# A change to a kernel

A Trainium2 kernel in raw Bass. Each change is traced through the code before it is run; then its result is given, and at the end why.

## The inputs

From the reference program:

~~~python
D_MODEL = 1024
BATCH = 1
SEQ = 256
DEPTH = 2
N_A = DEPTH // 2
N_B = DEPTH - N_A
CONV_W = 3
N_HEADS = 8
HEAD_DIM = D_MODEL // N_HEADS
BLOCK = 256
TOPK = 3
Q_CHUNK = 32
ROT_DIM = HEAD_DIM // 4
ROPE_THETA = 500000.0
MEM_LEN = 256
MEM_HEADS = 4
MEM_HEAD_DIM = D_MODEL // MEM_HEADS
D_FF = ((8 * D_MODEL + 3 * 256 - 1) // (3 * 256)) * 256
EPS = 1e-6
DEPTH_2 = 1
DN_HEADS = 8
DN_HEAD_DIM = 128
DN_WIDTH = DN_HEADS * DN_HEAD_DIM
CONV_K = 5
CHUNK = 64
MLA_HEADS = 8
Q_LORA = 512
KV_LORA = 256
NOPE_DIM = 128
ROPE_DIM = 64
V_DIM = 128
QK_DIM = NOPE_DIM + ROPE_DIM
MLA_WIDTH = MLA_HEADS * V_DIM
ROPE_THETA_2 = 10000.0
Q_BLOCK = 128
N_EXPERTS = 16
CAPACITY_FACTOR = 2
D_EXPERT = 1024
N_BRANCHES = 2
N_MOD = 6
IN_SPLITS = (3 * DN_WIDTH,
             DN_WIDTH,
             2 * DN_HEADS,
             2 * DN_HEADS,
             Q_LORA,
             KV_LORA,
             ROPE_DIM,
             N_BRANCHES * D_MODEL)
N_IN = sum(IN_SPLITS)
def setup_inputs(seed=0):
    out = dict(first_inputs(seed))
    for name, value in second_inputs(seed + 1).items():
        if name != "x":
            out[name + "_2"] = value
    return out
def setup_inputs(seed=0):
    import zlib
    import numpy as np
    out = dict(_drawn_inputs(seed))
    spreads = {}
    factors = {'norm_mem': 8.0,
     'norm_memkv': 8.0,
     'norm_ffn': 3.278,
     'norm_final': 2.714,
     'kv_norm': 8.0,
     'b_mod_2': 4.165,
     'g_mix_2': 5.612,
     'a_log_2': 2.745,
     'dn_o_gain_2': 8.0,
     'q_gain_2': 8.0,
     'w_uq_2': 3.131,
     'kv_gain_2': 8.0,
     'g_ffn_2': 5.005}
    for name, (base, spread) in spreads.items():
        noise = np.random.default_rng([zlib.crc32(name.encode()), seed]).standard_normal(out[name].shape)
        drawn = base * np.exp(spread * noise) if base else spread * noise
        out[name] = __import__('jax').numpy.asarray(drawn.astype(out[name].dtype))
    for name, factor in factors.items():
        out[name] = (out[name] * factor).astype(out[name].dtype)
    return out
~~~

## The kernel

This version passes the check below. Parts that the changes do not touch are left out, as marked.

~~~python
import math
import concourse.bass as bass
import numpy as np
from concourse import mybir
ALU = mybir.AluOpType
ACT = mybir.ActivationFunctionType
F32 = mybir.dt.float32
F32R = mybir.dt.float32r
I32 = mybir.dt.int32
AX_X = mybir.AxisListType.X
P = 128
EPS = 1e-6
RING = 4
# ... lines 14 to 16 left out
BANK = 512
SEQ = 256
D = 1024
KT = D // P
# ... lines 21 to 38 left out
class Queue:
    def __init__(self, sem, chain):
        self.sem, self.n, self.ops = sem, 0, []
        self.chain, self.links = chain, 0
    def do(self, fn, *after):
        self.n += 1
        def run(e):
            for sem, value in after:
                e.wait_ge(sem, value)
            fn(e).then_inc(self.sem, 1)
        self.ops.append(run)
        return (self.sem, self.n)
    def raw(self, fn):
        self.ops.append(fn)
class Chain:
    def __init__(self, e, sem, base):
        self.e, self.sem, self.base, self.k = e, sem, base, 0
    def link(self, ins):
        self.k += 1
        ins.then_inc(self.sem, 1)
        self.e.wait_ge(self.sem, self.base + self.k)
    def link_but_one(self, ins, last=False):
        self.k += 1
        ins.then_inc(self.sem, 1)
        if self.k > 1:
            self.e.wait_ge(self.sem, self.base + self.k - (0 if last else 1))
def build(nc, A, out):
    sbuf_at = {}
    top = [0]
    def place(name, shape, dt, offset=None):
        size = 4 * int(np.prod(shape[1:]))
        if offset is None:
            offset = top[0]
            top[0] += (size + 31) // 32 * 32
        sbuf_at[name] = offset
        return nc.alloc_sbuf_tensor_at(name, list(shape), dt, offset=BASE + offset)
    BASE = (nc.sbuf_base + 63) // 64 * 64
    S = {n: nc.alloc_semaphore(n) for n in (
# ... lines 77 to 79 left out
    raw_in = [nc.alloc_semaphore(f"raw_in{s}") for s in range(RING)]
# ... lines 81 to 86 left out
    G = bank[:4]
    X = bank[4:]
# ... lines 89 to 92 left out
    ident = place("ident", [P, P], F32)
# ... lines 94 to 108 left out
    F0 = top[0]
# ... lines 110 to 123 left out
    def finish(rows_done, rows):
        stored = nc.alloc_semaphore("stored")
# ... lines 126 to 155 left out
        (dst, src), = parts
# ... lines 157 to 161 left out
    def load_chunks(n, source, base, beside=None):
        def run(e):
            def one(c, u):
                slot = (base + u) % RING
                m = base + c
                e.wait_ge(S["chunk_used"], m + 1)
# ... lines 168 to 177 left out
    def hi_split(e, m, slot):
# ... lines 179 to 181 left out
        e.wait_ge(S["chunk_used"], m + 1)
        w = width_of(m)
        e.activation(whi[slot][:, 0:w], raw[slot][:, 0:w], ACT.Copy).then_inc(S["hi_ready"], 1)
    def lo_split(e, m, slot):
        e.wait_ge(S["hi_ready"], m + 1)
        e.wait_ge(S["chunk_used"], m + 1)
# ... lines 188 to 193 left out
    def gemm(n, source, pe_chunk, act_chunk=None, dve_chunk=None, ready=(), act_ready=(),
# ... lines 195 to 208 left out
        def run_pe(e):
            for sem, value in ready:
                if (sem, value) not in tiles_of:
                    e.wait_ge(sem, value)
            def one(c, u):
                slot = (base + u) % RING
                first = isinstance(c, int) and c == 0
# ... lines 216 to 223 left out
                pe_chunk(e, c, (u + b0) % RING, slot).then_inc(S["chunk_used"], 1)
# ... lines 225 to 233 left out
        def runner(split, chunk, waits, sem, evbase, links, chain):
            def run(e):
                def one(c, u):
                    splits(e, c, u, split)
                    if chunk is not None:
                        if isinstance(c, int) and c == 0:
                            for s_, v_ in waits:
                                e.wait_ge(s_, v_)
                        e.wait_ge(S["chunk_used"], RING + base + c + 1)
                        ch = Chain(e, chain[0], chain[1] + c * links)
                        chunk(e, c, (u + b0) % RING, ch).then_inc(sem, 1)
                        assert ch.k == links, (ch.k, links)
                if chunk is not None and n >= 2 * RING:
                    for s_, v_ in waits:
                        e.wait_ge(s_, v_)
# ... lines 249 to 261 left out
    def chunk_in_parts(source, parts, bk=None, act_chunk=None, dve_chunk=None, act_ready=(), dve_ready=(), dve_links=0, by_dve=False, split_at=0, beside=None, apart=False):
# ... lines 263 to 282 left out
        def run_last(e):
            parts[-1](e, bk, slot).then_inc(S["chunk_used"], 1)
        def run_act(e):
            for w in act_ready:
                e.wait_ge(*w)
            e.wait_ge(S["chunk_used"], RING + base + 1)
            act_chunk(e, 0, bk, None).then_inc(S["act_evac"], 1)
        def run_dve(e):
            for w in dve_ready:
                e.wait_ge(*w)
            e.wait_ge(S["chunk_used"], RING + base + 1)
# ... lines 294 to 297 left out
        for i, part in enumerate(parts[1:-1], 1):
# ... lines 299 to 323 left out
    def fm_chunk(bh, bl, width=256, kts=KT):
        fs = width // P
# ... lines 326 to 354 left out
    def fm_part(bh, bl, f, ks=range(KT), width=256):
        def part(e, u, slot):
# ... lines 357 to 363 left out
        return part
    def tm_part(bh, bl, t, ks=range(KT), width=256):
        def part(e, u, slot):
            xs = slice(t * P, (t + 1) * P)
# ... lines 368 to 374 left out
        return part
    def tm_pairs(bh, bl, pairs, width=256):
        def part(e, u, slot):
            for t, k in pairs:
                xs = slice(t * P, (t + 1) * P)
# ... lines 380 to 385 left out
        return part
# ... lines 387 to 389 left out
    def copy_tm(dst, width=256, first=0):
        return lambda e, c, u, ch: e.activation(
            dst[:, :, bass.ds(first + c * width, width)],
            G[u][:, 0:TT * width].rearrange("p (t n) -> p t n", t=TT), ACT.Copy)
    def add_tm(dst, width=256):
# ... lines 395 to 401 left out
    vat, r = {}, 0
    for n_, k_ in VROWS:
        vat[n_] = r
# ... lines 405 to 411 stand in the diff
    mix_in = nc.alloc_semaphore("first_gain_in")
    x_in = nc.alloc_semaphore("x_in")
    pos_in = nc.alloc_semaphore("positions_in")
    ang = place("ang", [P, 4, SEQ], F32, offset=sbuf_at["a_hi"] + 16384)
    pos_f = place("pos_f", [P, 2, SEQ], F32, offset=sbuf_at["a_hi"] + 20480)
    angles = place("angles", [P, 4, SEQ], F32, offset=sbuf_at["a_lo"] + 16384)
    pos_i = place("pos_i", [P, 2, SEQ], I32, offset=sbuf_at["a_lo"] + 20480)
# ... lines 419 to 422 left out
    def load_vectors(e):
        for n_, k_ in VROWS[1:]:
            src = A[n_]
            flat = src.rearrange(" ".join("abc"[:len(src.shape)]) + " -> (" + " ".join("abc"[:len(src.shape)]) + ")")
            e.dma_start(vrow[vat[n_]:vat[n_] + k_, 0, :], flat.rearrange("(k p) -> k p", p=P)).then_inc(misc, 16)
        w5 = A["conv_w_2"][0].rearrange("w (k p) -> (w k) p", p=P)
# ... lines 429 to 435 stand in the diff
    MISC = (misc, 16 * (len(VROWS) + 4))
    t_ones = pool.do(lambda e: e.memset(ones[:, :], 1.0))
    t_nh = pool.do(lambda e: e.memset(neg_half[:, :], -0.5))
    t = pool.do(lambda e: e.memset(eps[:, :], EPS))
    t_eps = pool.do(lambda e: e.memset(eps[:, 0:1], 128 * EPS), t)
    pool.do(lambda e: e.memset(ident[:, :], 0.0))
    t = pool.do(lambda e: e.memset(swap1[:, :], 0.0))
    t_id = pool.do(lambda e: e.affine_select(out=ident[:, :], in_=ident[:, :], compare_op=ALU.not_equal,
# ... lines 444 to 452 left out
    for n_ in range(4):
        dve.raw(lambda e, n_=n_: e.memset(small[:, 164 + n_:165 + n_], 0.0).then_inc(S["chunk_used"], 1))
    act.do(lambda e: e.activation(small[:, 160:161], neg_half[:, 0:1], ACT.Square), t_nh)
    for n_ in range(4):
        dve.raw(lambda e, n_=n_: e.memset(small[:, 179 + n_:180 + n_], 0.0).then_inc(S["act_evac"], 1))
        dve.raw(lambda e, n_=n_: e.memset(small[:, 168 + n_:169 + n_], 0.0).then_inc(S["dve_evac"], 1))
        dve.raw(lambda e, n_=n_: e.memset(small[:, 172 + n_:173 + n_], 0.0).then_inc(S["lo_ready"], 1))
    xfree = {0: None, 1: None, 2: None, 3: None}
# ... lines 461 to 463 left out
    def rstd_rows(src, ready, width, half=None, by_act=False):
# ... lines 465 to 467 left out
        a_ = dve.do(lambda e: e.tensor_tensor_reduce(
# ... lines 469 to 472 left out
        t = dve.do(lambda e: e.tensor_scalar(rs, ss, 1.0 / width, EPS, ALU.mult, ALU.add), a_, b_)
# ... lines 474 to 488 left out
    def turn_rows(src, ready, by_pair=None):
# ... lines 490 to 501 left out
    def split_features(toks, gain, free, into=None, behind=None):
# ... lines 503 to 631 left out
        tp = softmax(0, ts)
# ... lines 633 to 651 left out
        xfree[0] = xfree[1] = t_soft[heads - 1]
# ... lines 653 to 669 left out
    KEEP = F0 + 43072
    MW = D // 4
    cw = place("cw", [P, KT, 64], F32, offset=F0 + 41024)
    csil = place("csil", [P, KT], F32, offset=KEEP + 256)
    mrow = place("mrow", [P, MW], F32, offset=KEEP + 288)
    bcol = place("bcol", [P, 48], F32, offset=KEEP + 1312)
    bpair = place("bpair", [P, 16], F32, offset=KEEP + 1504)
    xgain, xbias = small[:, 140:148], small[:, 148:156]
    mod_used = nc.alloc_semaphore("mod_used")
    side_in = [nc.alloc_semaphore(f"mod_in{s}") for s in range(RING)]
# ... lines 680 to 682 left out
    def mod_load(v_, j):
        n_ = MOD_ORDER.index(v_)
        def load(e):
            if n_:
                e.wait_ge(mod_used, 4 * (n_ - 1) + j + 1)
            e.dma_start(side[j][:, :, :], A["w_mod_2"][0].rearrange("(k p) n -> p k n", p=P)
                        [:, 2 * j:2 * j + 2, v_ * D:(v_ + 1) * D]).then_inc(side_in[j], 16)
        return load
    def modulate(v_, j):
        n_ = MOD_ORDER.index(v_)
# ... lines 693 to 708 left out
                t = dve.do(lambda e: e.tensor_tensor(mrow[:, :], mrow[:, :], G[3][:, 0:MW], ALU.add), done, t_mod["row"])
# ... lines 710 to 712 left out
    mem_in = nc.alloc_semaphore("mem_in")
# ... lines 714 to 716 left out
    for t_ in range(TT):
# ... lines 718 to 721 left out
    def unread_identity(n):
        def run(e):
            e.wait_ge(*t_id)
            for _ in range(n):
                e.matmul(G[2][:, 0:P], ident[:, :], ident[:, :], start=True, stop=True)
        pe.raw(run)
    unread_identity(8)
    t = pe.do(lambda e: e.transpose(G[3][:, 0:16], vrow[0:16, 0, :], ident[0:16, 0:16]), (mix_in, 16), t_id)
# ... lines 730 to 738 left out
    for j in range(2):
        tp_ = pool.do(lambda e, j=j: e.tensor_copy(pos_f[:, j, :], pos_i[:, j, :]), (pos_in, 48))
        t = pool.do(lambda e, j=j: e.tensor_scalar(ang[:, 0, :], pos_f[:, j, :], invf[:, j:j + 1], None, ALU.mult), tp_, t)
        for q, shift in ((0, 0.25), (1, 0.0)):
# ... lines 743 to 745 left out
            for part, (a_, b_) in zip((TP1, TP2, TP3), ((0, 2), (2, 3), (3, 2))):
                t = pool.do(lambda e, p_=part, b_=b_: e.tensor_scalar(ang[:, b_, :], ang[:, 1, :], -p_, None, ALU.mult), t)
                t = pool.do(lambda e, a_=a_, b_=b_: e.tensor_tensor(ang[:, b_, :], ang[:, b_, :], ang[:, a_, :], ALU.add), t)
# ... lines 749 to 752 left out
    def copy_bc(first):
        return lambda e, c, u, ch: e.activation(bc_flat[:, (first + c) * BANK:(first + c + 1) * BANK], G[u][:, :], ACT.Copy)
    gemm(4, cols(W), fm_chunk(h_hi, h_lo), act_chunk=copy_bc(0), ready=[th])
    sp.raw(load_vectors)
    sp.raw(load_mem)
    V0 = X[0]
# ... lines 759 to 772 stand in the diff
    mem_rows = norm_rows(mem, [(mem_in, 16), th], by_act=True)
    gemm(4, cols(W, first=D), fm_chunk(h_hi, h_lo), act_chunk=copy_bc(4))
    t_bc = act_evacs()
    def conv_chunk(e, c, u, ch):
# ... lines 777 to 794 left out
    keys2 = [place("keys2a", [P, 6, SEQ], F32, offset=sbuf_at["a_lo"] + 16 * SEQ * 4),
             place("keys2b", [P, 2, SEQ], F32, offset=sbuf_at["a_hi"] + 16 * SEQ * 4)]
    t_memkv = split_features(turn_rows(xn, mem_rows), lambda k: col("norm_memkv", k), [t_vcol], into=h2)
    ev0 = st.evac_v
    gemm(4, cols(W, first=2 * D), fm_chunk(h_hi, h_lo), dve_chunk=conv_chunk, dve_links=9,
# ... lines 800 to 804 left out
    for j, (tab, n_) in enumerate(((rope1, ROT), (rope2, P))):
# ... lines 806 to 808 left out
    def mem_attention(l, features, into, key, vector):
# ... lines 810 to 812 left out
        if l == 0:
            gemm(2, cols(W, first=D), tm_chunk(*features), act_chunk=copy_tm(vv), act_ready=[x_ready])
        else:
            gemm(1, cols(W, first=D + 512), tm_chunk(*features), act_chunk=copy_tm(vv, first=512), act_ready=[x_ready],
# ... lines 817 to 828 left out
        to = attention(4, 2, 256 ** -0.5, score, vv, (pb0, pb1), ptb, [act_evacs(), dve_evacs()], free=[all_used()],
                       vector=vector)
# ... lines 831 to 871 left out
    down_bank = nc.alloc_semaphore("down_bank")
    down_n = {"n": 0}
    def down(n, source, beside, held):
# ... lines 875 to 878 left out
        def chunk(e, c, u, slot):
# ... lines 880 to 882 left out
            for kb in ([(kk, b) for b in DOWN_BANKS for kk in range(2)] if last else
                       [(kk, b) for kk in range(2) for b in DOWN_BANKS]):
                kk, b = kb
# ... lines 886 to 905 left out
    def gemm_straight(n, source, chunk, beside, held=0):
        base = st.n
        load_chunks(n, source, base, beside)
        def run_pe(e):
            for c in range(n):
                e.wait_ge(S["hi_ready"], base + c + 1)
                e.wait_ge(S["lo_ready"], RING + base + c + 1)
                chunk(e, c, c % RING, (base + c) % RING).then_inc(S["chunk_used"], 1)
# ... lines 914 to 921 left out
    def rope_fm(buf, tiles, tab, swap, rows, ready, tmp, first=0, between=None):
# ... lines 923 to 925 left out
        for j in range(n):
            kk = min(2, tiles - 2 * j)
# ... lines 928 to 987 left out
    to = attention(8, 1, 128 ** -0.5, score1, vv, (pb0, pb1), ptb, [t_q, t1, t_causal],
                   causal=causal, free=[all_used()], vector=0, beside={h: lambda: next(memory_side) for h in range(8)})
    gemm(4, cols(A["moba_w_o"][0]), tm_chunk(a_hi, a_lo), dve_chunk=add_tm(x), ready=[to])
    mem_attention(1, (h_hi, h_lo), h2, lambda k: keys2[k // 6][:, k % 6, :], 4)
    A0 = sbuf_at["a_hi"]
    XN = sbuf_at["xn"]
# ... lines 994 to 1002 left out
    gt_in, gfin_in = nc.alloc_semaphore("gt_in"), nc.alloc_semaphore("gfin_in")
    def load_late(e):
        for w in mem_done:
            e.wait_ge(*w)
        for j, v_ in enumerate((2, 5)):
            e.dma_start(gtb[:, j, :], A["b_mod_2"][:, v_ * D:(v_ + 1) * D].broadcast_to((P, D))).then_inc(gt_in, 16)
        e.dma_start(gfin[:, :], A["norm_final"].rearrange("(a d) -> a d", a=1).broadcast_to((P, D))).then_inc(gfin_in, 16)
        for j, nm in enumerate(("a_log_2", "dt_bias_2")):
            e.dma_start(dtb[:, j, :], A[nm].rearrange("a b c -> a (b c)").broadcast_to((P, 16))).then_inc(gfin_in, 16)
    def modulation_prepare():
        after = [all_used(), dve_evacs()]
        row = t_mod["row"]
        t0 = dve.do(lambda e: e.memset(mexp[:, :], 0.0), *after)
        for c in range(4):
            cs = slice(32 * c, 32 * c + 32)
            t1 = dve.do(lambda e, c=c, cs=cs: e.tensor_copy(mexp[cs, c * MW:(c + 1) * MW], mrow[cs, :]), t0, row)
        t = dve.do(lambda e: e.tensor_reduce(srow[:, :], ident[:, :].rearrange("p (c v) -> p v c", c=4), AX_X, ALU.add), t_id, *after)
        for j, v_ in enumerate((2, 5)):
            t2 = dve.do(lambda e, j=j, v_=v_: e.tensor_scalar(sel[:, j, :], ones[:, :], srow[:, v_:v_ + 1], None, ALU.mult), t)
        return row, t1, t2
    def modulation_rows(prepared):
# ... lines 1024 to 1032 stand in the diff
                mcol[:, j, :].rearrange("p (c h) -> p c h", h=2), src,
                bcol[:, 8 * v_:8 * v_ + 8].rearrange("p (c h) -> p c h", h=2), ALU.add), tp)
            if gain:
# ... lines 1036 to 1046 stand in the diff
            for hf in range(2):
                b = 1 + hf
                hs = slice(hf * BANK, (hf + 1) * BANK)
                tp = pe.do(lambda e, j=j, b=b, hs=hs: e.matmul(X[b][:, :], sel[:, j, :], mexp[:, hs], start=True, stop=True),
# ... lines 1051 to 1058 left out
    def gained(t_, hf, xs, tok):
        hs = slice(hf * BANK, (hf + 1) * BANK)
# ... lines 1061 to 1091 left out
    for hf in range(2):
# ... lines 1093 to 1100 left out
    for t_ in range(TT):
        t_x0 = dve.do(lambda e, t_=t_: e.tensor_scalar(x[:, t_, :], xn[:, t_, :], roots[:, t_:t_ + 1], None, ALU.mult), t_root1, th)
    Win = A["w_in_2"][0]
    S0 = sbuf_at["w_mod0"]
# ... lines 1105 to 1158 left out
    conv_silu = nc.alloc_semaphore("conv_silu")
# ... lines 1160 to 1214 left out
        return chunk_in_parts(cols(Win, first=C_Z + c * 256), [tm_part(h_hi, h_lo, t_, ks_) for t_ in range(TT) for ks_ in np.array_split(range(KT), pieces // 2)],
                              act_chunk=lambda e, c_, u, ch: e.activation(
                                  zs[:, :, c * 256:(c + 1) * 256], G[u][:, :].rearrange("p (t n) -> p t n", t=TT),
                                  ACT.Copy if c < 2 else ACT.Silu),
                              act_ready=[mod_done], bk=bk)
# ... lines 1220 to 1227 left out
        cs = slice(64 * b, 64 * b + 64)
        t_swap2 = half_swap(swap2[cs, cs], ROPE_2, t)
    gemm(3, cols(Win, first=C_CQ), fm_chunk(h_hi, h_lo), act_chunk=lat_evac, ready=[th], act_ready=[th, t_x0])
# ... lines 1231 to 1233 left out
        dst = slot[:, 0:KT * 96].rearrange("p (k n) -> p k n", k=KT)
# ... lines 1235 to 1251 left out
    for t_ in range(TT):
        tp = pe.do(lambda e, t_=t_: e.transpose(X[2][:, t_ * 96:t_ * 96 + 96], krab[:, t_ * P:(t_ + 1) * P], ident[0:96, 0:96]),
                   t_krab, xfree[2])
# ... lines 1255 to 1257 left out
    for j, (k0, k1) in enumerate(((0, 4), (4, 6))):
        tp = sums_done[j]
        t2 = dve.do(lambda e, j=j, n_=(k1 - k0) * P: e.tensor_scalar(rl[:, j, :], X[j][:, 0:SEQ], 1.0 / n_, EPS, ALU.mult, ALU.add), tp, th)
        xfree[j] = t2
        t3 = act.do(lambda e, j=j: e.activation(rl[:, j, :], rl[:, j, :], ACT.Sqrt), t2)
        t3 = dve.do(lambda e, j=j: e.reciprocal(rl[:, j, :], rl[:, j, :]), t3)
        for k in range(k0, k1):
            g_ = col("q_gain_2", k) if j == 0 else col("kv_gain_2", k - 4)
            t4 = dve.do(lambda e, j=j, k=k, g_=g_: e.scalar_tensor_tensor(
# ... lines 1267 to 1271 left out
    for t_ in range(TT):
        tp = pe.do(lambda e, t_=t_: e.transpose(X[3][:, t_ * P:(t_ + 1) * P], krT[:, t_, :, :].rearrange("p a n -> p (a n)"), ident[:, :]),
                   t_krT, xfree[3])
    t_krr = xfree[3] = act.do(lambda e: e.activation(krr[:, :], X[3][:, 0:SEQ], ACT.Copy), tp)
    conv[0].chunk(1)
    def uq_chunk(e, c, u, slot):
        e.wait_ge(*(xfree_at[c] if c < 2 else (S["act_evac"], ea_uq + c - 1)))
        w_hi, w_lo = (w[slot][:, 0:4 * 384].rearrange("p (k n) -> p k n", k=4) for w in (whi, wlo))
        pairs = [(G[u][:, hh * SEQ:(hh + 1) * SEQ], lambda w, k, hh=hh: w[:, k, 2 * P * hh:2 * P * hh + P]) for hh in range(2)]
        pairs.append((X[c % 2][:, 0:SEQ], lambda w, k: w[:, k, P:2 * P]))
        for dst, of in pairs:
# ... lines 1283 to 1292 left out
    rotated_in = [nc.alloc_semaphore(f"rotated_in{c}") for c in range(4)]
# ... lines 1294 to 1297 left out
        dst, v = uq_views(c, slot)
# ... lines 1299 to 1308 left out
    def ukv_chunk(e, c, u, slot):
        e.wait_ge(*(xfree_at[2 + c] if c < 2 else (S["act_evac"], ea_kv)))
        for hh in range(2):
            dst = G[u][:, hh * SEQ:(hh + 1) * SEQ]
            for k in range(2):
                a_ = k * BANK + hh * 256
# ... lines 1315 to 1318 left out
        for t_ in range(TT):
# ... lines 1320 to 1334 left out
        xfree[b] = t_ukv
# ... lines 1336 to 1339 left out
    tp = pe.do(lambda e: e.matmul(X[2][:, 0:SEQ], swap2[:, :], krr[:, :], start=True, stop=True), t_krr, t_swap2, xfree[2])
# ... lines 1341 to 1343 left out
        cs = slice(64 * b, 64 * b + 64)
        dve.do(lambda e, b=b, cs=cs: e.tensor_tensor(krz[b][cs, :], krr[cs, :], krt[cs, :], ALU.add), t, t_l)
# ... lines 1346 to 1360 left out
    for b in range(2):
        cs = slice(64 * b, 64 * b + 64)
        pool.do(lambda e, b=b, cs=cs: e.memset(blk[cs, cs], 1.0), t)
        pool.do(lambda e, b=b, cs=cs: e.memset(hal[cs, b, :], 1.0), t)
        t2 = pool.do(lambda e, b=b, cs=cs: e.memset(tri[cs, :, cs], 1.0), t)
        pool.do(lambda e, cs=cs: e.affine_select(out=id64[cs, :], in_=id64[cs, :], compare_op=ALU.not_equal,
                                                 fill=1.0, base=0, pattern=[[-1, CH]], channel_multiplier=1), t2)
        pool.do(lambda e, cs=cs: e.affine_select(out=tri[cs, 0, cs], in_=tri[cs, 0, cs], compare_op=ALU.is_ge,
                                                 fill=0.0, base=0, pattern=[[1, CH]], channel_multiplier=-1), t2)
        pool.do(lambda e, cs=cs: e.affine_select(out=tri[cs, 1, cs], in_=tri[cs, 1, cs], compare_op=ALU.is_ge,
                                                 fill=0.0, base=0, pattern=[[-1, CH]], channel_multiplier=1), t2)
# ... lines 1372 to 1376 left out
        for d_ in range(2):
            v_ = msk[cs, 0, d_, :].rearrange("p (n s) -> p n s", s=2)
# ... lines 1379 to 1382 left out
        for l in range(6):
            sz = 2 ** (l + 1)
            v_ = lev[cs, l, :].rearrange("p (n s) -> p n s", s=sz)
# ... lines 1386 to 1420 left out
        for t_ in range(TT):
# ... lines 1422 to 1770 left out
    def sig_tm(dst, func, first=0):
# ... lines 1772 to 1806 left out
    to = attention(8, 1, 192 ** -0.5, score2, vm, (pb0, pb1), ptb, [t_ukv, t_rope2, t_kz], free=[all_used()],
                   beside={"first": z_second, **{h: lambda h=h: beside_head(h) for h in range(1, 8)}},
                   behind={h: lambda h=h: behind_head(h) for h in (2, 4, 6, 7)})
# ... lines 1810 to 1812 left out
        gemm(1, cols(Win, first=col0 + c * 256), tm_chunk(h_hi, h_lo), act_chunk=sig_tm(dst, func, c * 256), act_ready=list(free))
# ... lines 1814 to 1884 left out
        for n_ in range(3):
# ... lines 1886 to 1904 left out
    def ga_part(c):
        pairs = [(t_, k) for t_ in range(TT) for k in range(KT)]
        return chunk_in_parts(cols(Win, first=C_G + c * 256), [tm_pairs(h_hi, h_lo, pairs[a_:b_]) for a_, b_ in ((0, 5), (5, 10), (10, 16))],
                              split_at=1 if c < 3 else None, act_chunk=lambda e, c_, u, ch: sig_tm(ga, ACT.Sigmoid, c * 256)(e, 0, u, ch), act_ready=group[0].done)
# ... lines 1909 to 1929 left out
    class OutNorm:
# ... lines 1931 to 1969 left out
        def features(self, j, bk, *free):
# ... lines 1971 to 1977 left out
            at = 8 * (1 - self.grp) + 2 * j
# ... lines 1979 to 2003 left out
        xfree[b] = xl[b][0]
# ... lines 2005 to 2010 left out
    def dn_part(e, dst, slot, ks, ts=range(TT)):
# ... lines 2012 to 2033 left out
    def unread_heads(n):
        b, waits = (dn_bank + 2) % RING, list(bank_free[(dn_bank + 2) % RING])
# ... lines 2036 to 2042 left out
        xfree[j] = onorm[1].features(j, X[j], xfree[j])
# ... lines 2044 to 2055 left out
        for kk in range(2):
# ... lines 2057 to 2063 left out
    def merged_features(c, t_in):
        tp = turn_columns(merged, c, X[c], t_in, xfree[c])
        x3 = X[c][:, :].rearrange("p (k t) -> p k t", k=2)
        dsl = slice(2 * c, 2 * c + 2)
        th = act.do(lambda e: e.activation(h_hi[:, dsl, :], x3, ACT.Copy), tp)
        tl = dve.do(lambda e: e.tensor_tensor(h_lo[:, dsl, :], x3, h_hi[:, dsl, :].bitcast(F32), ALU.subtract), th)
        xfree[c] = tl
# ... lines 2071 to 2074 left out
    rw_in = nc.alloc_semaphore("router_in")
    cE, m8, sm, iot = small[:, 64:80], small[0:N_EXP, 80:88], small[:, 88:96].rearrange("p (a t) -> p a t", a=4), small[:, 96:128]
    by_k = lambda v_: mcol[:, v_, :].rearrange("p (k a) -> p k a", a=1).broadcast_to((P, KT, N_EXP))
    zr = place("zr", [N_EXP, SEQ], F32, offset=sbuf_at["rope2"])
# ... lines 2079 to 2087 left out
        tp = pe.do(lambda e: e.matmul(X[3][:, 0:N_EXP], ones[:, :], aff[:, 0, 0, :], start=True, stop=True), t_b, xfree[3])
        xfree[3] = dve.do(lambda e: e.tensor_copy(cE, X[3][:, 0:N_EXP]), tp)
# ... lines 2090 to 2093 left out
    for c in range(1, 4):
        half = chunk_in_parts(cols(A["w_o_dn_2"][0], first=c * 256),
                              [lambda e, u, slot, c=c, t=t: dn_chunk(c, (t,))(e, 0, u, slot) for t in range(TT)],
                              dve_chunk=merge(c), dve_links=1, by_dve=True, split_at=0 if c < 3 else None)
        next(half)
# ... lines 2099 to 2102 left out
            t_cE = router_constant()
        for _ in half:
            pass
        t_merge[c] = dve_evacs()
# ... lines 2107 to 2119 stand in the diff
                yield "w_gate_2", x_, j
            for j in range(4):
                yield "w_up_2", x_, j
            if x_:
                for j in range(4):
# ... lines 2125 to 2134 stand in the diff
        e.dma_start(rw[:, :, :], A["w_router_2"][0].rearrange("(k p) n -> p k n", p=P)).then_inc(rw_in, 16)
        for n_ in range(3):
            load_expert(e, n_)
    sp.raw(early_experts)
    def next_experts(c):
        def run(e):
            if c == 2:
                e.wait_ge(*t_gated)
            for n_ in ((3, 4), (5,), (6,))[c]:
                load_expert(e, n_)
# ... lines 2145 to 2148 left out
    mk_ = place("mk_", [E, SEQ], F32, offset=sbuf_at["rope2"] + 1024)
    act.do(lambda e: e.activation(small[:, 177:178], neg_half[:, 0:1], ACT.Exp))
    def residual(c):
        def chunk(e, c_, u, ch):
            if c:
                e.wait_ge(S["dve_evac"], ev_r + c)
            cs = slice(c * 256, (c + 1) * 256)
# ... lines 2156 to 2162 left out
    def row_squares(c, t_in):
        for t_ in range(TT):
            cs = slice(c * 256, (c + 1) * 256)
# ... lines 2166 to 2174 left out
        tp = turn_columns(x, c, X[b], t_in, xfree[b])
# ... lines 2176 to 2192 left out
        for hf in range(2):
# ... lines 2194 to 2197 left out
        for t_ in range(TT):
# ... lines 2199 to 2203 left out
    def out_part(ks):
        def part(e, u, slot):
# ... lines 2206 to 2244 left out
    Sa = place("Sa", [P, TT, E * C], F32R, offset=sbuf_at["rope1"])
# ... lines 2246 to 2249 left out
    hx = [place(f"hx{j}", [P, KT * C], F32, offset=sbuf_at["h_lo"] + 6144 + 1024 * j) for j in range(2)]
    hT = [place(f"hT{j}", [P, 2, P], F32, offset=F0 + 41024 + 1024 * j) for j in range(2)]
# ... lines 2252 to 2264 left out
    for t_ in range(TT):
# ... lines 2266 to 2277 left out
    for t_ in range(TT):
        tp = pe.do(lambda e, t_=t_: e.transpose(X[1][0:E, t_ * P:(t_ + 1) * P], a0[:, t_, :], ident[:, :]), t_aff, xfree[1])
# ... lines 2280 to 2282 left out
    xfree[1] = t
    for r_ in range(C // 8):
        a_, b_ = r_ % 2, (r_ + 1) % 2
        t = dve.do(lambda e, a_=a_: e.max(m8, cur[:, a_, :]), t)
        t = dve.do(lambda e, a_=a_, b_=b_: e.match_replace(cur[:, b_, :], m8, cur[:, a_, :], -1.0), t)
    ps = cur[:, 1, :]
    t_mk = dve.do(lambda e: e.tensor_scalar(mk_[:, :], cur[:, 0, :], 0.0, None, ALU.is_lt), t)
    for t_ in range(TT):
        tp = pe.do(lambda e, t_=t_: e.transpose(X[1][:, t_ * E:(t_ + 1) * E], mk_[:, t_ * P:(t_ + 1) * P], ident[0:E, 0:E]),
# ... lines 2292 to 2294 left out
    for t_ in range(TT):
        tp = pe.do(lambda e, t_=t_: e.transpose(X[0][:, t_ * E:(t_ + 1) * E], ps[:, t_ * P:(t_ + 1) * P], ident[0:E, 0:E]), t, xfree[0])
# ... lines 2297 to 2299 left out
    H = E // 2
    half = lambda buf, t_, hf: buf[:, t_, hf * H * C:(hf + 1) * H * C].rearrange("p (e c) -> p e c", e=H)
    by_half = lambda v_, t_, hf: v_[:, t_, hf * H:(hf + 1) * H].rearrange("p (e a) -> p e a", a=1).broadcast_to((P, H, C))
    t_S = {}
    for hf in range(2):
        for t_ in range(TT):
            t_S[hf, t_] = dve.do(lambda e, t_=t_, hf=hf: e.tensor_tensor(
                half(Sa, t_, hf), iot.rearrange("p (a c) -> p a c", a=1).broadcast_to((P, H, C)),
                by_half(a1, t_, hf), ALU.is_equal), t, t_i)
    e_used, e_silu, e_hid, e_turned, e_hT, e_yev, e_gates, e_out = (nc.alloc_semaphore(n_) for n_ in (
        "expert_chunk_used", "expert_silu", "expert_hidden", "expert_turned", "expert_hidden_T",
        "expert_y_dve", "gates_turned", "expert_group_out"))
# ... lines 2312 to 2324 stand in the diff
    def first_gate(j, gathered):
        def run(e):
            e.wait_ge(*gathered)
            expert_chunk(e, "w_gate_2", 0, j, XG[0][:, 0:W4], lambda k: xeT[:, k, 0:C])
        pe.raw(run)
    for n_, (hf, k) in enumerate((hf, k) for hf in range(2) for k in range(KT)):
        b = 1 + n_ % 3
# ... lines 2332 to 2338 stand in the diff
        xfree[b] = xe_at[k]
        if n_ in (2, 4, 6, 8):
            first_gate(n_ // 2 - 1, xe_at[min(n_ - 1, KT - 1)])
    e4 = lambda buf, t_: buf[:, t_, :].rearrange("p (e c) -> p e c", e=E)
    for t_ in range(TT):
        t_SG = dve.do(lambda e, t_=t_: e.tensor_tensor(
# ... lines 2345 to 2369 stand in the diff
            if x_ >= 2:
                e.wait_ge(e_hid, x_ - 1)
            for name, o_ in (("w_gate_2", 0), ("w_up_2", W4)):
                for j in range(4):
                    if x_ == 0 and o_ == 0:
                        continue
                    expert_chunk(e, name, x_, j, XG[x_ % 2][:, o_:o_ + W4], lambda k: xeT[:, k, x_ * C:(x_ + 1) * C])
                    if x_ == E - 1:
                        unread(e, XG[E % 2], 4, Sa[:, 0, 0:384])
        def down(x_):
            e.wait_ge(e_hT, x_ + 1)
            if x_ == E - 1:
                into = XG[E % 2]
            elif x_:
                e.wait_ge(e_yev, x_)
                into = XD
            else:
# ... lines 2387 to 2393 stand in the diff
                    unread(e, XT, (2, 4, 2, 6)[j], Sa[:, 0, 0:384])
        def turn_hidden(x_):
            e.wait_ge(e_hid, x_ + 1)
            if x_:
                e.wait_ge(e_hT, x_)
# ... lines 2399 to 2405 stand in the diff
            e.wait_ge(*xe_at[KT - 1])
            for g_ in range(E // 4):
                for t_ in range(TT):
                    o_ = (g_ % 2) * SEQ + t_ * P
                    ins = e.transpose((XD, XT)[g_ // 2][:, o_:o_ + P], SG[:, t_, g_ * P:(g_ + 1) * P], ident[:, :])
# ... lines 2411 to 2417 left out
        for x_ in range(E):
# ... lines 2419 to 2424 left out
            if x_ == E - 1:
                unread(e, XG[E % 2], 4, Sa[:, 0, 0:384])
# ... lines 2427 to 2433 left out
    g2_in = nc.alloc_semaphore("g_final_in")
    def act_experts(e):
        for w in done_before:
            e.wait_ge(*w)
        def silu(x_):
# ... lines 2439 to 2441 left out
            e.activation(sg[x_ % 2][:, :], XG[x_ % 2][:, 0:W4], ACT.Silu).then_inc(e_silu, 1)
        def hidden_T(x_):
            e.wait_ge(e_turned, x_ + 1)
            if x_ >= 2:
                e.wait_ge(*used("w_down_2", x_ - 2, 3))
            e.activation(hT[x_ % 2][:, :, :], XT[:, 0:W4].rearrange("p (c q) -> p c q", c=2), ACT.Copy).then_inc(e_hT, 1)
# ... lines 2448 to 2458 left out
    def dve_experts(e):
        for w in done_before:
            e.wait_ge(*w)
        def hidden(x_):
# ... lines 2463 to 2465 left out
            e.tensor_tensor(hx[x_ % 2][:, :], sg[x_ % 2][:, :], XG[x_ % 2][:, W4:2 * W4], ALU.mult).then_inc(e_hid, 1)
        def y(x_):
            e.wait_ge(*used("w_down_2", x_, 3))
# ... lines 2469 to 2525 left out
~~~

## The check

Each version is built for the chip and then run in the instruction-level simulator with its race detector on. The run must end, and the outputs must be finite and agree with the reference within bounds. A version can fail by a data race, a semaphore race, a deadlock, NaN or inf, wrong values, a read of memory that it has not written, or a refusal by the build. The simulator fills memory that was never written with NaN and refuses most reads of bytes that still belong to an earlier tile. The race detector takes semaphore waits and drains, with what follows from them, as order. Queue order serves between TensorE's matmuls and transposes, except in the row-tile case below; on another engine it does not order a compute instruction's write after an earlier compute instruction's read, whatever the distance. It also counts as data races, when nothing orders them, two engines on one PSUM bank and 32-partition quadrant, reads included; two matmuls from different row tiles of one tiling mode into one bank and quadrant; and two Pool instructions in which different Q7 cores both read or both write the same 16 partitions, the cores being counted from each operand's start partition. A wait on an engine's compute instruction covers its earlier compute instructions. Most reads of SBUF or PSUM bytes last written under another tensor's name are refused, padding included.

## Change 1, to the kernel above

~~~diff
--- before.py
+++ after.py
@@ -405,7 +405,7 @@
         r += k_
     V1 = r
     vrow = place("vrow", [P, 3, P], F32, offset=F0 + 32832)
-    vpair = place("vpair", [12, 256], F32, offset=F0 + 34368)
+    vpair = place("vpair", [6, 512], F32, offset=F0 + 34368)
     def col(name, k=0):
         return vcol[:, vat[name] + k:vat[name] + k + 1]
     misc = nc.alloc_semaphore("vectors_in")
@@ -429,7 +429,7 @@
         e.dma_start(vrow[0:CONV2 * 24, 1, :], w5).then_inc(misc, 16)
         e.dma_start(vrow[0:48, 2, :], A["b_mod_2"].rearrange("a (k p) -> (a k) p", p=P)).then_inc(misc, 16)
         for j, v_ in enumerate((A["b_mod_2"][:, 3 * D:4 * D], A["b_mod_2"][:, 4 * D:5 * D], A["g_ffn_2"])):
-            e.dma_start(vpair[4 * j:4 * j + 4, :], v_.rearrange("a (c n) -> (a c) n", c=4)).then_inc(misc, 16)
+            e.dma_start(vpair[2 * j:2 * j + 2, :], v_.rearrange("a (c n) -> (a c) n", c=2)).then_inc(misc, 16)
         e.dma_start(invf[:, :], A["inv_freq"]).then_inc(pos_in, 16)
         for j, nm in enumerate(("positions", "positions_2")):
             e.dma_start(pos_i[:, j, :], A[nm].broadcast_to((P, SEQ))).then_inc(pos_in, 16)
@@ -759,14 +759,14 @@
     pe.do(lambda e: e.transpose(V0[:, 0:V1], vrow[0:V1, 0, :], ident[0:V1, 0:V1]), MISC, (mix_in, 16), t_id, xfree[0])
     pe.do(lambda e: e.transpose(V0[:, 128:128 + 120], vrow[0:120, 1, :], ident[0:120, 0:120]))
     pe.do(lambda e: e.transpose(V0[:, 248:296], vrow[0:48, 2, :], ident[0:48, 0:48]))
-    pairs = vpair[:, :].rearrange("r (p h) -> r h p", h=2)
-    for h in range(2):
-        t = pe.do(lambda e, h=h: e.transpose(V0[:, 296 + 12 * h:308 + 12 * h], pairs[:, h, :], ident[0:12, 0:12]))
+    fours = vpair[:, :].rearrange("r (p h) -> r h p", h=4)
+    for h in range(4):
+        t = pe.do(lambda e, h=h: e.transpose(V0[:, 296 + 6 * h:302 + 6 * h], fours[:, h, :], ident[0:6, 0:6]))
     dve.do(lambda e: e.tensor_copy(vcol[:, 16:V1], V0[:, 16:V1]), t)
     dve.do(lambda e: e.tensor_copy(bcol[:, :], V0[:, 248:296]))
-    by_pair = V0[:, 296:320].rearrange("p (h j c) -> p j c h", h=2, j=3)
+    by_four = V0[:, 296:320].rearrange("p (h j c) -> p j c h", h=4, j=3)
     for j, dst in enumerate((bpair[:, 0:8], bpair[:, 8:16], xgain)):
-        dve.do(lambda e, j=j, dst=dst: e.tensor_copy(dst.rearrange("p (c h) -> p c h", h=2), by_pair[:, j, :, :]))
+        dve.do(lambda e, j=j, dst=dst: e.tensor_copy(dst.rearrange("p (c h) -> p c h", h=4), by_four[:, j, :, :]))
     t_vcol = xfree[0] = dve.do(lambda e: e.tensor_copy(vcol[:, 128:248], V0[:, 128:248]))
     t = act.do(lambda e: e.activation(csil[:, :], vcol[:, vat["c_2"]:vat["c_2"] + KT], ACT.Silu), t_vcol)
     t_cw = dve.do(lambda e: e.tensor_copy(cw[:, :, 32:33], csil[:, :].rearrange("p (k a) -> p k a", a=1)), t, t_cw0)
@@ -1024,9 +1024,11 @@
         row, t1, t2 = prepared
         for h in range(2):
             tp = pe.do(lambda e, h=h: e.transpose(X[0][:, h * P:(h + 1) * P], mrow[:, h * P:(h + 1) * P], ident[:, :]), row, xfree[0])
-        for h in range(2):
-            tp = pe.do(lambda e, h=h: e.transpose(X[0][:, (2 + h) * P:(3 + h) * P], mrow[:, :].rearrange("p (q h) -> p h q", h=2)[:, h, :],
-                                                  ident[:, :]))
+        for h in range(4):
+            for a_ in range(2):
+                t4 = pe.do(lambda e, h=h, a_=a_: e.matmul(X[3][64 * a_:64 * a_ + 64, h * P:(h + 1) * P],
+                                                          mrow[:, :].rearrange("p (q h) -> p h q", h=4)[:, h, :], ident[:, :],
+                                                          start=True, stop=True), xfree[3])
         for j, (v_, gain) in enumerate(((0, None), (1, "g_mix_2"), (3, None), (4, "g_ffn_2"))):
             src = X[0][:, 0:2 * P].rearrange("p (h c v) -> p c h v", h=2, c=4)[:, :, :, v_]
             t = dve.do(lambda e, j=j, v_=v_, src=src: e.tensor_tensor(
@@ -1036,11 +1038,15 @@
                 t = dve.do(lambda e, j=j, gain=gain: e.scalar_tensor_tensor(
                     out=mcol[:, j, :], in0=mcol[:, j, :], scalar=1.0, in1=vcol[:, vat[gain]:vat[gain] + KT],
                     op0=ALU.add, op1=ALU.mult), t)
-        pv = X[0][:, 2 * P:4 * P].rearrange("p (h c v) -> p v c h", h=2, c=4)
-        ch2 = lambda v_: v_.rearrange("p (c h) -> p c h", h=2)
-        t = dve.do(lambda e: e.tensor_tensor(ch2(xbias), pv[:, 4, :, :], ch2(bpair[:, 8:16]), ALU.add), tp, t)
-        t = dve.do(lambda e: e.scalar_tensor_tensor(out=xgain, in0=xbias, scalar=1.0, in1=xgain, op0=ALU.add, op1=ALU.mult), t)
-        t = dve.do(lambda e: e.tensor_tensor(ch2(xbias), pv[:, 3, :, :], ch2(bpair[:, 0:8]), ALU.add), t)
+        for a_ in range(2):
+            fs = slice(64 * a_, 64 * a_ + 64)
+            pv = X[3][fs, :].rearrange("p (h c a v) -> p a v c h", h=4, c=2, a=2)[:, a_, :, :, :]
+            ch4 = lambda v_, fs=fs: v_[fs, :].rearrange("p (c h) -> p c h", h=4)
+            t = dve.do(lambda e, pv=pv, ch4=ch4: e.tensor_tensor(ch4(xbias), pv[:, 4, :, :], ch4(bpair[:, 8:16]), ALU.add), t4, t)
+            t = dve.do(lambda e, fs=fs: e.scalar_tensor_tensor(out=xgain[fs, :], in0=xbias[fs, :], scalar=1.0, in1=xgain[fs, :],
+                                                               op0=ALU.add, op1=ALU.mult), t)
+            t = dve.do(lambda e, pv=pv, ch4=ch4: e.tensor_tensor(ch4(xbias), pv[:, 3, :, :], ch4(bpair[:, 0:8]), ALU.add), t)
+        xfree[3] = t
         xfree[0] = t
         tcol = t
         for j in range(2):
@@ -2107,13 +2113,20 @@
     t_merged = t_merge[3]
     first_split(st.n + 1)
     E, C = N_EXP, CAP
-    NSLOT = 22
+    NSLOT, NCH = 22, 12 * E
     first = st.n + 4
     ring_at = [sbuf_at[f"{n_}{(first + i) % RING}"] for i in range(RING) for n_ in ("w_raw", "w_hi")]
-    wexp = [place(f"w_exp{i}", [P, 2, D], F32, offset=at)
-            for i, at in enumerate((F0 + 24576, F0 + 32768, A0 + 16384, A0 + 24576, A0 + 32768, S0, S0 + 24576,
-                                    S0 + 8192, S0 + 16384, A0, A0 + 8192, *ring_at, A0 + 40960, XN, sbuf_at["x"]))]
+    NP = NSLOT // 2
+    free_in_order = (F0 + 24576, F0 + 32768, A0 + 16384, A0 + 24576, A0 + 32768, S0, S0 + 24576,
+                     S0 + 8192, S0 + 16384, A0, A0 + 8192, *ring_at, A0 + 40960, XN, sbuf_at["x"])
+    pair_of = [next((i, j) for i in range(NSLOT) for j in range(NSLOT)
+                    if free_in_order[i] == a_ and free_in_order[j] == a_ + 8192)
+               for a_ in (F0 + 24576, A0 + 16384, S0, S0 + 16384, A0, *(min(free_in_order[i], free_in_order[i + 2]) for i in (11, 12, 15, 16)), A0 + 32768)] + [(20, 21)]
+    chunk_of = {i: 2 * m + hf for m, two in enumerate(pair_of) for hf, i in enumerate(two)}
+    wexp = {n_: place(f"w_exp{n_}", [P, 2, D], F32, offset=free_in_order[i]) for i, n_ in chunk_of.items()}
+    wpair = [place(f"w_pair{m}", [P, 4, D], F32, offset=free_in_order[two[0]]) for m, two in enumerate(pair_of[:-1])]
     e_in = [nc.alloc_semaphore(f"expert_in{s_}") for s_ in range(NSLOT)]
+    pair_in = [nc.alloc_semaphore(f"expert_pair_in{m}") for m in range(NP)]
     def order():
         for x_ in range(E):
             for j in range(4):
@@ -2125,10 +2138,29 @@
                     yield "w_down_2", x_ - 1, j
         for j in range(4):
             yield "w_down_2", E - 1, j
-    def load_expert(e, n_):
-        name, x_, j = list(order())[n_]
-        e.dma_start(wexp[n_ % NSLOT][:, :, :],
-                    A[name][0][x_][256 * j:256 * j + 256, :].rearrange("(p k) n -> p k n", k=2)).then_inc(e_in[n_ % NSLOT], 16)
+    def pair_rows(m):
+        name, x_, j = list(order())[2 * m]
+        return A[name][0][x_][256 * j:256 * j + 512, :].rearrange("(p k) n -> p k n", k=4)
+    def load_half(e, n_, sem):
+        e.dma_start(wexp[n_ % NSLOT][:, :, :], pair_rows(n_ // 2)[:, n_ % 2 * 2:n_ % 2 * 2 + 2, :]).then_inc(sem, 16)
+    def load_expert(e, i):
+        load_half(e, chunk_of[i], e_in[chunk_of[i]])
+    def load_pair(e, m):
+        if m == NCH // 2 - 1:
+            for hf in range(2):
+                load_half(e, 2 * m + hf, e_in[hf])
+        elif m % NP == NP - 1:
+            for hf in range(2):
+                load_half(e, 2 * m + hf, pair_in[m % NP])
+        else:
+            e.dma_start(wpair[m % NP][:, :, :], pair_rows(m)).then_inc(pair_in[m % NP], 16)
+    def landed(n_):
+        m = n_ // 2
+        if n_ < NSLOT:
+            return e_in[n_], 16
+        if m == NCH // 2 - 1:
+            return e_in[n_ % 2], 32
+        return pair_in[m % NP], (32 if m % NP == NP - 1 else 16) * (m // NP)
     def early_experts(e):
         for w in t_o:
             e.wait_ge(*w)
@@ -2312,13 +2344,15 @@
     XG, XD, XT = X[0:2], X[2], X[3]
     chunk_at = {key: n_ for n_, key in enumerate(order())}
     W4 = D // 4
+    def group_of(name, row, c):
+        return row[:, c * W4:(c + 1) * W4] if name == "w_down_2" else row.rearrange("p (q c) -> p c q", c=4)[:, c, :]
     def expert_chunk(e, name, x_, j, dst, lhs):
         n_ = chunk_at[name, x_, j]
-        e.wait_ge(e_in[n_ % NSLOT], 16 * (n_ // NSLOT + 1))
+        e.wait_ge(*landed(n_))
         for kk in range(2):
             for c in range(4):
                 ins = e.matmul(dst[32 * c:32 * c + 32, :], lhs(2 * j + kk),
-                               wexp[n_ % NSLOT][:, kk, c * W4:(c + 1) * W4],
+                               group_of(name, wexp[n_ % NSLOT][:, kk, :], c),
                                start=(j == 0 and kk == 0), stop=(j == 3 and kk == 1))
         ins.then_inc(e_used, 1)
     xe_at = {}
@@ -2332,7 +2366,7 @@
         cs = slice(hf * H * C, (hf + 1) * H * C)
         for i, (t_, part) in enumerate((t_, part) for t_ in range(TT) for part in (x_hi, x_lo)):
             tp = pe.do(lambda e, b=b, k=k, t_=t_, part=part, i=i, cs=cs: e.matmul(
-                X[b][:, 0:H * C], part[:, t_, (k // 2) * 256:(k // 2 + 1) * 256].rearrange("p (q h) -> p h q", h=2)[:, k % 2, :], Sa[:, t_, cs],
+                X[b][:, 0:H * C], part[:, t_, (k // 4) * 512:(k // 4 + 1) * 512].rearrange("p (q h) -> p h q", h=4)[:, k % 4, :], Sa[:, t_, cs],
                 start=(i == 0), stop=(i == 3)), t_S[hf, t_], t_rows[t_], xfree[b])
         xe_at[k] = act.do(lambda e, b=b, k=k, cs=cs: e.activation(xeT[:, k, cs], X[b][:, 0:H * C], ACT.Identity,
                                                                   bias=xbias[:, k:k + 1], scale=xgain[:, k:k + 1]), tp, *cap_free)
@@ -2345,25 +2379,25 @@
             e4(SG, t_), e4(Sa, t_).bitcast(F32), a0[:, t_, :].rearrange("p (e a) -> p e a", a=1).broadcast_to((P, E, C)), ALU.mult), tp)
     done_before = [(S["pe_done"], pe.n), (S["act_done"], act.n), (S["dve_done"], dve.n), act_evacs(), dve_evacs()]
     act.do(lambda e: e.activation(small[:, 178:179], neg_half[:, 0:1], ACT.Silu))
-    NCH = 12 * E
     def used(name, x_, j):
         return (e_used, chunk_at[name, x_, j] + 1)
     def sp_experts(e):
-        for n_ in range(7, NCH):
-            if n_ == 7:
+        for i in range(7, NSLOT):
+            if i == 7:
                 e.wait_ge(*t_merged)
-            elif 11 <= n_ < 19:
-                e.wait_ge(S["chunk_used"], RING + first - 4 + (n_ - 11) // 2 + 1)
-            elif n_ == 19:
+            elif 11 <= i < 19:
+                e.wait_ge(S["chunk_used"], RING + first - 4 + (i - 11) // 2 + 1)
+            elif i == 19:
                 e.wait_ge(*t_x1)
-            elif n_ == 20:
+            elif i == 20:
                 e.wait_ge(*t_rows[1])
-            elif n_ == 21:
+            elif i == 21:
                 e.wait_ge(*t_held)
                 e.wait_ge(*x_read[1])
-            elif n_ >= NSLOT:
-                e.wait_ge(e_used, n_ - NSLOT + 1)
-            load_expert(e, n_)
+            load_expert(e, i)
+        for m in range(NP, NCH // 2):
+            e.wait_ge(e_used, 2 * (m - NP) + 2)
+            load_pair(e, m)
     sp.raw(sp_experts)
     def pe_experts(e):
         def gate_up(x_):
@@ -2387,7 +2421,7 @@
                 e.wait_ge(e_gates, 2)
                 into = XD
             for j in range(4):
-                expert_chunk(e, "w_down_2", x_, j, into[:, 0:W4], lambda k: hT[x_ % 2][:, k % 2, (k // 2) * C:(k // 2 + 1) * C])
+                expert_chunk(e, "w_down_2", x_, j, into[:, 0:W4], lambda k: hT[x_ % 2][:, k // 4, (k % 4) * C:(k % 4 + 1) * C])
                 if x_ == E - 2:
                     unread(e, XG[E % 2], 4, Sa[:, 0, 0:384])
                 elif x_ == E - 1:
@@ -2399,7 +2433,7 @@
             else:
                 e.wait_ge(e_gates, 2)
             for c in range(2):
-                ins = e.transpose(XT[:, c * P:(c + 1) * P], hx[x_ % 2][:, :].rearrange("p (q h) -> p h q", h=2)[:, c, :], ident[:, :])
+                ins = e.transpose(XT[:, c * P:(c + 1) * P], hx[x_ % 2][:, c * P:(c + 1) * P], ident[:, :])
             ins.then_inc(e_turned, 1)
         def turn_gates():
             e.wait_ge(*t_SG)
~~~

### Trace

1. Hunks in order.
- a. `vpair` goes from [12,256] to [6,512] at F0+34368.
- b. Its loads write two rows of 512 each, still three DMAs on `misc`.
- c. Four transposes into V0[:, 296:320], and the copies into `bpair` and `xgain` use h=4.
- d. `modulation_rows`: eight matmuls into X[3] replace two transposes into X[0].
- e. `xbias`/`xgain` are formed per partition half from X[3], and `xfree[3]` is set.
- f. The slots are renumbered by `chunk_of`. New: `wpair` tensors over the same bytes, semaphores `pair_in`, and `NCH` moved up.
- g. `load_half`, `load_pair`, `landed`.
- h. `group_of`, and the wait in `expert_chunk`.
- i. The gather uses stride 4.
- j. `sp_experts` loads pairs from m=11.
- k. The `hT` index in `down`.
- l. Contiguous `hx` transposes.

2. Hunks a, b. A row grows from 1024 to 2048 bytes, so it spans F0+34368 to F0+36416. `vrow` (1536 bytes from 32832) ends at 34368. The next printed placement is `cw` at F0+41024. Other tenants of 35392..36416 would be in lines left out. The DMA count on `misc` is unchanged, so `MISC` holds.

3. Hunk c. `vpair[2j+c, 4p+h]` holds feature 512c+4p+h of vector j. Transpose h writes 6 columns at 296+6h, and the last ends at 320. The column is 296+6h+2j+c, which matches "(h j c)" with h=4, j=3, c=2. The destination index is k=4c+h. The transposes follow the first one, which waits on `MISC`, on the PE queue. The DVE's first copy waits on `t`, the last transpose, and later DVE copies are behind that wait.

4. Hunk d. `mrow` is [128,256]. From the untouched `src` view, row 32c'+v, column n holds feature 256c'+n of vector v. The stationary operand is `mrow` viewed "p (q h) -> p h q" at h: K=128, M=64. The moving operand is `ident` [128,128]. The output has 64 partitions starting at 0 or 64, and its columns h*128..h*128+127 end at 512, one bank. All eight matmuls use all 128 rows, so no row tiles differ. Each has `start=True` and overwrites. The Trainium skill, PSUM — Partial Sum Buffer, states that the first-matmul flag clears bits and leaves data, so the earlier columns survive. They wait on `xfree[3]` and follow the transposes that wait on `row`. Whether `xfree[3]` covers the last reader of X[3] here depends on lines left out.

5. Hunk e values. The view is column = 128h + 64c + 32a + v, so row c'=2c+a. Partition 64a+q receives feature 256(2c+a)+4q+h = 512c+4p+h, agreeing with step 3. Both SBUF inputs start at the same partition, and only one input is in PSUM. Each DVE instruction waits on the previous `t`, and the first also waits on `t4`. `xfree[0] = t` still covers the reads of X[0].

6. Hunks i, g. The gather for k takes feature 512(k//4)+4q+k%4. Chunk n with j=2j'+hf takes `pair_rows(m)[:, 2hf:2hf+2]`, whose row is 512j'+4p+2hf+kk. `lhs(2j+kk)` is k=4j'+2hf+kk, so k//4=j' and k%4=2hf+kk. These match. Groups in `order()` have four chunks, so chunk 2m has j=0 or 2.

7. Hunks h, k, l. `group_of` gives column group c, column q = hidden feature 4q+c. `hx[32c+s, q]` transposed by halves gives `hT[p, c2, 32c+s]` = feature 512c2+4p+c. The new index `hT[:, k//4, (k%4)*C...]` is feature 512(k//4)+4p+k%4, equal to the down row. The values are consistent.

8. Hunk f pairing. Indices of `free_in_order` by pair:
- m0 (0,1); m1 (2,3); m2 (5,7); m3 (8,6); m4 (9,10).
- m5..8 are {11,13}, {12,14}, {15,17}, {16,18}, which needs ring slots 8192 bytes apart. The placements of `w_raw`/`w_hi` are left out.
- m9 (4,19); m10 (20,21).

Each i keeps its address and its free-wait in `sp_experts` and `next_experts`, so first loads are ordered as before. Only the chunk held at each address changes. Loads wait on events that precede the expert phase, so the changed arrival order forms no cycle.

9. `landed` counts. There are 192 chunks and 96 pairs.
- n<22: `e_in[n]` reaches 16.
- m=11: one DMA on `pair_in[0]`, wait 16*1.
- m=21: two halves on `pair_in[10]`, wait 32*1, so both halves are needed.
- m=87: wait 32*7=224, after seven such pairs (21, 32, ..., 87).
- m=88: wait 16*8 on `pair_in[0]`.
- m=95: n=190 and 191 go to slots 14 and 15, on `e_in[0]` and `e_in[1]`, which go from 16 to 32. The first increments were long since awaited by the PE.

Can a later load meet an earlier wait? Pair m is issued after `e_used >= 2(m-11)+2`, that is, after both chunks of pair m-11 completed. For m=11 the value is 2, and for m=95 it is 170 (chunks 168, 169, slots 14, 15). That wait also closes the write-after-read on the slot. `e_used` follows `order()`, whose sequence is unchanged.

10. Names of the bytes. `load_pair` for m=11 runs `dma_start(wpair[0][:, :, :], ...)`, which writes F0+24576..F0+40960 under the name `w_pair0`. The reader is `group_of(name, wexp[n_ % NSLOT][:, kk, :], c)`. For n=22 that is `wexp[0]`, a separate tensor placed as `w_exp0` at the same offset. Is there a write under `w_exp0` between the pair load and the read? `load_half` for slot 0 runs only in the first round (chunk 0). Later halves go to slots 20, 21 and finally 14, 15. No printed line reads through `wpair`, and `wexp` is not a view of it. Chunk 22 is the third down chunk of expert 0 (0-7 gate/up 0, 8-15 gate/up 1 and 16-19 down 0 would put it elsewhere, so the position is recounted in the next step).

11. Recount. x_=0 yields chunks 0-7. x_=1 yields 8-15, then down 0 at 16-19. x_=2 gate takes 20-23. Chunk 22 is therefore `w_gate_2`, expert 2, j=2. Its matmul waits on `pair_in[0] >= 16`, so the bytes were certainly last written as `w_pair0`. The check refuses most reads of bytes last written under another tensor's name. This happens on every schedule, and again for every pair with m%11 below 10, except m=95.

12. Weighing. Layouts, semaphore counts and slot reuse close in steps 3 to 9. Three things rest on unprinted lines: a tenant under the wider `vpair`, the pairing of ring slots, and the state of `xfree[3]`. None shows a fault in the printed code. The read in steps 10 and 11 is certain from the printed lines. The forecast is a refused read at the first matmul of chunk 22, which reads `w_exp0` over bytes written as `w_pair0`.

Verdict before the run: it reads memory that it has not written, or goes out of bounds (chance of passing: 23 in 100).

### Result

The version read memory that it had not written, or went out of bounds.

~~~text
RuntimeError: Attempt to read data for sbuf tensor w_exp0_184 (id: 141) accessed memory that's potentially conflicting with
  - w_pair0_206 (line 74, 
~~~

## Trying a fix

Steps 10 and 11 found this fault. The refused read is of w_exp0_184 (id 141), which chunk 22 uses; w_pair0_206 is the writer, and its entry is cut after "line 74,". Reads must choose the name their load used, for every pair slot.

~~~diff
--- before.py
+++ after.py
@@ -2345,4 +2345,9 @@
     chunk_at = {key: n_ for n_, key in enumerate(order())}
     W4 = D // 4
+    def held_in(n_):
+        m = n_ // 2
+        if n_ < NSLOT or m == NCH // 2 - 1 or m % NP == NP - 1:
+            return wexp[n_ % NSLOT][:, :, :]
+        return wpair[m % NP][:, n_ % 2 * 2:n_ % 2 * 2 + 2, :]
     def group_of(name, row, c):
         return row[:, c * W4:(c + 1) * W4] if name == "w_down_2" else row.rearrange("p (q c) -> p c q", c=4)[:, c, :]
@@ -2353,5 +2358,5 @@
             for c in range(4):
                 ins = e.matmul(dst[32 * c:32 * c + 32, :], lhs(2 * j + kk),
-                               group_of(name, wexp[n_ % NSLOT][:, kk, :], c),
+                               group_of(name, held_in(n_)[:, kk, :], c),
                                start=(j == 0 and kk == 0), stop=(j == 3 and kk == 1))
         ins.then_inc(e_used, 1)
~~~

`held_in` follows the cases of `load_pair`: chunks below 22, pairs with m % 11 == 10 and pair 95 read through `wexp`, the rest through `wpair`. Addresses, counts and allocations stay as they were, so no space total changes. Steps 3 to 9 close the layouts and slot reuse. What remains is a race behind the refused read, or a wrong value, likely around the wider `vpair` or X[3], whose neighbours are partly left out. A pass is the likelier outcome. Chance of passing: 84 in 100.

The patched version passed the check.

The pass, in the simulator and not on a chip, confirms that agreeing names lift the refusal, and no second fault showed. The patch quiets the check while the program does the same as before: addresses, loads and waits are unchanged, so nothing of the change is given up. No run tested a hunk alone.

## Why change 1 failed

The check's description decides the case: most reads of bytes last written under another tensor's name are refused, and this one was. Before the change, load and matmul both used `wexp[n_ % NSLOT]`, so reuse of a slot kept one name.

From the code, only the checker objects. The read is ordered by `landed`, the overwrite by `e_used`, and the two `wexp` tensors of a pair placed together cover exactly its `wpair` tensor.

The trace in hindsight. Step 10 decided it by comparing the writer's name with the reader's; step 11 placed the read at chunk 22.

Step 10 is false in "Chunk 22 is the third down chunk of expert 0". It is `w_gate_2`, expert 2, j=2, as step 11 corrected. Step 2 is false in "Other tenants of 35392..36416 would be in lines left out": the printed diff places a `wexp` tensor of 8192 bytes at F0+32768, and now `w_pair0` as well, over those bytes. The `wexp` tensor already overlapped the narrower `vpair`. The counts of step 9 recompute: 192 chunks, 96 pairs, 32*7=224 at m=87, 16*8 at m=88, wait 170 at m=95.

Steps 2, 4 and 8 rested on left-out lines: any further tenants under the wider `vpair`, the state of `xfree[3]`, and the ring slot spacing. The patched version keeps all three, so none of them fails the check.

To carry over. When a change adds a second placed tensor over existing bytes, list the name each write uses and the name each reader uses, for the first round, for the reuse of a slot and for each special case. If the last write before a read uses another name than the read, the check refuses most such reads even when the waits are right.
